# A change to a kernel

A Trainium2 kernel in raw Bass. Each change is traced through the code before it is run; then its result is given, and at the end why.

## The inputs

From the reference program:

~~~python
D_MODEL = 1024
BATCH = 1
SEQ = 1024
DEPTH = 1
A_W = D_MODEL // 2
CONV_A = 31
B_W = D_MODEL // 2
CONV_B = 3
C_HEADS = 8
C_HEAD_DIM = 64
C_W = C_HEADS * C_HEAD_DIM
Q_BLOCK = 128
M_HEADS = 4
M_HEAD_DIM = 64
M_W = M_HEADS * M_HEAD_DIM
MEM_LEN = 256
N_BRANCH = 4
ALPHA = (2.0 * DEPTH) ** 0.25
BETA = (8.0 * DEPTH) ** -0.25
LN_EPS = 1e-5
SPLITS = (
    2 * A_W, A_W,
    B_W, B_W, B_W, B_W,
    C_W, C_W, C_W, C_HEADS, C_W,
    M_W, M_W,
    N_BRANCH * D_MODEL,
)
IN_COLS = sum(SPLITS)
SPLIT_CUTS = tuple(int(c) for c in np.cumsum(SPLITS)[:-1])
kernel_name = 'hybrid_gated_conformer_shortconv_fox_memxattn'
_drawn_inputs = setup_inputs
def setup_inputs(seed: int = 0) -> dict:
    key = jax.random.key(seed)
    ks = jax.random.split(key, 20)
    f32 = jnp.float32
    nrm = lambda k, shape, scale: jax.random.normal(k, shape, f32) * scale
    return {
        'x': nrm(ks[0], (BATCH, SEQ, D_MODEL), 1.0),
        'mem': nrm(ks[1], (BATCH, MEM_LEN, D_MODEL), 1.0),
        'w_in': nrm(ks[2], (DEPTH, D_MODEL, IN_COLS), D_MODEL ** -0.5),
        'b_forget': jax.random.uniform(ks[3], (DEPTH, C_HEADS), f32, 1.0, 5.0),
        'conv_a_w': nrm(ks[4], (DEPTH, CONV_A, A_W), CONV_A ** -0.5),
        'conv_a_b': nrm(ks[5], (DEPTH, A_W), 0.02),
        'ln_a_g': 1.0 + nrm(ks[6], (DEPTH, A_W), 0.05),
        'ln_a_b': nrm(ks[7], (DEPTH, A_W), 0.02),
        'conv_b_w': nrm(ks[8], (DEPTH, CONV_B, B_W), CONV_B ** -0.5),
        'w_kv_mem': nrm(ks[9], (DEPTH, D_MODEL, 2 * M_W), D_MODEL ** -0.5),
        'mem_ln_g': 1.0 + nrm(ks[10], (D_MODEL,), 0.05),
        'mem_ln_b': nrm(ks[11], (D_MODEL,), 0.02),
        'p_a': nrm(ks[12], (DEPTH, A_W, D_MODEL), BETA * A_W ** -0.5),
        'p_b': nrm(ks[13], (DEPTH, B_W, D_MODEL), BETA * B_W ** -0.5),
        'p_c': nrm(ks[14], (DEPTH, C_W, D_MODEL), BETA * C_W ** -0.5),
        'p_m': nrm(ks[15], (DEPTH, M_W, D_MODEL), BETA * M_W ** -0.5),
        'w_out': nrm(ks[16], (DEPTH, D_MODEL, D_MODEL), BETA * D_MODEL ** -0.5),
        'ln_g': 1.0 + nrm(ks[17], (DEPTH, D_MODEL), 0.05),
        'ln_b': nrm(ks[18], (DEPTH, D_MODEL), 0.02),
    }
def setup_inputs(seed=0):
    import zlib
    import numpy as np
    out = dict(_drawn_inputs(seed))
    spreads = {}
    factors = {'mem': 5.878,
     'b_forget': 188.16,
     'conv_a_b': 64.0,
     'ln_a_g': 200.0,
     'ln_a_b': 200.0,
     'w_kv_mem': 5.636,
     'mem_ln_g': 8.0,
     'mem_ln_b': 22.44,
     'p_m': 5.514,
     'ln_b': 2.909,
     'conv_a_w': 2.865,
     'conv_b_w': 8.0,
     'p_b': 8.0,
     'p_c': 64.0}
    for name, (base, spread) in spreads.items():
        noise = np.random.default_rng([zlib.crc32(name.encode()), seed]).standard_normal(out[name].shape)
        drawn = base * np.exp(spread * noise) if base else spread * noise
        out[name] = __import__('jax').numpy.asarray(drawn.astype(out[name].dtype))
    for name, factor in factors.items():
        out[name] = (out[name] * factor).astype(out[name].dtype)
    return out
~~~

## The kernel

This version passes the check below. Parts that the changes do not touch are left out, as marked.

~~~python
from contextlib import ExitStack
import concourse.bass as bass
from concourse import mybir
F32 = mybir.dt.float32
F32R = mybir.dt.float32r
ACT = mybir.ActivationFunctionType
ALU = mybir.AluOpType
AX = mybir.AxisListType
P = 128
BIG = 1.0e30
def hybrid_mixer(nc, xT, x, mem, w_in, b_forget, conv_a_wT, conv_a_b, ln_a_g, ln_a_b, conv_b_wT,
                 w_kv_mem, mem_ln_g, mem_ln_b, p_a, p_b, p_c, p_m, w_out, ln_g, ln_b, out):
# ... lines 13 to 15 left out
    NT = T // P
# ... lines 17 to 142 left out
    probs = at_("probs", [P, 2, T], F32, 160 * KB)
# ... lines 144 to 206 left out
    rinv = small("rinv", [P, 2, 2])
# ... lines 208 to 221 left out
    with ctx:
# ... lines 223 to 328 left out
        s_ri = sem("row_sum_inverted")
        s_pn = sem("probs_normalised")
# ... lines 331 to 358 left out
        UNITS = 2 * NT
        def batches(i):
            first, last = 1 - i % 2, 2 * (i // 2) + 1
            slots = list(range(first, last + 1))
            return [slots[n:n + 4] for n in range(0, len(slots), 4)]
        TB_HEAD = sum(len(batches(i)) for i in range(NT))
        TB_PAIR = 2 + 2 * TB_HEAD
# ... lines 366 to 401 left out
        def _(sp):
# ... lines 403 to 484 left out
            def bias_row(c, a):
                sp.wait_ge(s_sp, UNITS * c + NT * (a + 1))
# ... lines 487 to 580 left out
        def _(pe):
# ... lines 582 to 749 left out
            def scores(c, u):
                un, a, i = UNITS * c, u // NT % 2, u % NT
                if u % NT == 0:
                    pe.wait_ge(s_stkl, STK_PAIR * c + STK_HEAD * (u // NT + 1))
                if u > 0:
                    pe.wait_ge(s_sp, un + u)
# ... lines 756 to 763 left out
            def turn(c, u):
                i = u % NT
                top = 2 * (i // 2) + 1
                pe.wait_ge(s_pn, UNITS * c + u + 1)
                for n, slots in enumerate(batches(i)):
# ... lines 769 to 771 left out
                    for q, slot in enumerate(slots):
                        kt = top - slot
                        mm = nc.tensor.transpose(pt[:, x_ % 2, q * P:(q + 1) * P],
                                                 probs[:, u % 2, kt * P:(kt + 1) * P], ident[:, :])
# ... lines 776 to 798 left out
            def pair(c, last):
                s = 4 * c
                for u in range(UNITS):
# ... lines 802 to 805 left out
                    if u == 0 and c:
                        weigh(c - 1, UNITS // 2 - 1)
                    turn(c, u)
                    if u + 2 < UNITS or not last:
# ... lines 810 to 853 left out
            TB, PV, UN = TB_PAIR * CT, PV_PAIR * CT, UNITS * CT
# ... lines 855 to 880 left out
            weigh(CT - 1, UNITS // 2 - 1)
            for w in range(2 * NT):
                m_fill(PER * w, PER * w + 5)
                pe.wait_ge(s_pn, UN + w + 1)
                pe.wait_ge(s_tlo, TB + w - 1)
                for q in range(2 * MT):
                    mm = nc.tensor.transpose(pt[:, w % 2, q * P:(q + 1) * P],
                                             probs[:, w % 2, q * P:(q + 1) * P], ident[:, :])
# ... lines 889 to 946 left out
        def _(act):
            def x_hi(n, dst, src):
                nc.scalar.activation(dst, src, ACT.Copy).then_inc(s_xbh, 1)
            def w_hi_make(j):
# ... lines 951 to 959 left out
                nc.scalar.activation(ring_hi[:, j % RING, :, :], w_src(u, p), ACT.Copy).then_inc(s_rhi, 1)
            def copy(u, p):
# ... lines 962 to 965 left out
                nc.scalar.activation(dst[:, :], src, ACT.Copy).then_inc(s_copy, 1)
# ... lines 967 to 972 left out
            def tanh_first(u):
# ... lines 974 to 983 left out
                nc.scalar.activation(dst[:, 1, HALF:T], src[:, 1, HALF:T], ACT.Tanh, scale=0.5).then_inc(s_tanh, 1)
            def tanh_rest(u):
# ... lines 986 to 988 left out
                op = nc.scalar.activation(dst[:, 1, 0:HALF], bank_x(u), ACT.Tanh, scale=0.5)
                if PAIRS[u][0] in ("a_v", "g"):
                    op.then_inc(s_xfree[u % 2], 1)
                nc.scalar.activation(dst[:, 0, :], src[:, 0, :], ACT.Tanh, scale=0.5).then_inc(s_tanh, 1)
            def conv_first(ct):
# ... lines 994 to 999 left out
                for h in range(2):
                    nc.scalar.activation(po[:, h, :], glu[:, ct, h * HALF:(h + 1) * HALF], ACT.Identity,
                                         scale=cwa[:, ct, 0:1], bias=cab[:, ct:ct + 1]).then_inc(s_conv0, 1)
            def mean_hi():
                act.wait_ge(s_lsum, CT - 1)
                act.wait_ge(s_zst, 64)
                nc.scalar.activation(ln_hi[0][:, :], ln_sum[:, :], ACT.Copy).then_inc(s_lmh, 1)
# ... lines 1007 to 1009 left out
            def var_hi():
                act.wait_ge(s_qsum, CT - 1)
                nc.scalar.activation(ln_hi[1][:, :], ln_sum[:, :], ACT.Copy).then_inc(s_lmh, 1)
            def affine(ct):
                act.wait_ge(s_an, ct + 1)
                nc.scalar.activation(glu[:, ct, PAD_A:WA], glu[:, ct, PAD_A:WA], ACT.Identity,
                                     scale=lag[:, ct:ct + 1], bias=lab[:, ct:ct + 1]).then_inc(s_ag, 1)
            def a_tanh(ct):
# ... lines 1018 to 1020 left out
                nc.scalar.activation(slot[3][:, ct % 2, :], glu[:, ct, PAD_A:WA], ACT.Tanh, scale=0.5).then_inc(s_at, 1)
            def split_w(sh, j, nk=KT, free=True):
# ... lines 1023 to 1025 left out
                for k in pieces(nk):
                    nc.scalar.activation(w_hi[:, j % 2, k, :], w_raw[:, j % 2, k, :], ACT.Copy).then_inc(s_whi, 1)
            def first_hi_make(e):
                act.wait_ge(s_we[e], 16)
                nc.scalar.activation(first_w(e)[0], first_src(e), ACT.Copy).then_inc(s_ehi, 1)
            def first_tanh(g):
                act.wait_ge(s_grp, g + 1)
                nc.scalar.activation(slot[0][:, g % 2, g // 4 * HALF:(g // 4 + 1) * HALF], bank(g), ACT.Tanh,
                                     scale=0.5).then_inc(s_tanh0, 1)
            for k in range(KH):
                act.wait_ge(s_x11[k], 48)
                x_hi(k + 1, xT_hi[:, 0, k, :], r11[:, k, :])
                for n in range(2 * k, 2 * k + 2):
                    nc.scalar.activation(first_rows(n)[0], first_rows(n)[2], ACT.Copy).then_inc(s_ehi, 1)
# ... lines 1040 to 1066 left out
            for u in range(2, NP):
                name, pair_i = PAIRS[u]
                for i, p in enumerate(ORDER):
# ... lines 1070 to 1074 left out
                    if i == 0:
                        if PAIRS[u - 1][0] == "b_h":
                            for n in range(2):
# ... lines 1078 to 1080 left out
                                nc.scalar.activation(slot[1][:, n, :], slot[0][:, n, :], ACT.Identity,
                                                     scale=cwb[:, ct, 2:3]).then_inc(s_b0, 1)
# ... lines 1083 to 1094 left out
                            op = nc.scalar.activation(slot[2][:, 0, h * HALF:(h + 1) * HALF], po[:, h, :], ACT.Sqrt,
                                                      bias=eps[:, 0:1])
                        op.then_inc(s_sd, 1)
                    if u == AG0 and i < CT:
                        affine(i)
                        a_tanh(i)
                    if (u, i) == (AG0 + 1, 2):
                        act.wait_ge(s_rlo, NQ)
                        split_w(0, 0, free=False)
                    if (u, i) == (AG0 + 1, 5):
                        act.wait_ge(s_x12, 16)
                        act.wait_ge(s_sg, 2 * 2 + 2)
                        act.wait_ge(s_xfree[0], NP // 2 - 1)
                        nc.scalar.activation(xT_hi[:, 1, 0:KH, :], x12_raw[:, :, :], ACT.Copy).then_inc(s_x12h, 1)
                    if p == 3 and (u, p) in TANH_NO:
                        tanh_first(u)
                    if p == 4 and (u, p) in TANH_NO:
                        tanh_rest(u)
                    if p == 4 and name == "b_c":
                        act.wait_ge(s_prod, j + 1)
                        act.wait_ge(s_sum, SUM_NO[u, 3])
                        nc.scalar.activation(slot[0][:, 1, 0:HALF], bank_x(u), ACT.Copy).then_inc(s_xfree[0], 1)
            def evac_half(s, bank, h, func, scale):
                act.wait_ge(s_pj, 2 * s + h + 1)
                if h == 0:
                    act.wait_ge(s_pjfree, 2 * s)
                nc.scalar.activation(xt[:, h * HALF:(h + 1) * HALF], pj[:, bank, :], func, scale=scale).then_inc(s_xt, 1)
            act.wait_ge(s_wf, 16)
            act.wait_ge(s_wfs, 1)
            nc.scalar.activation(wf_stack[:, :, 0:HEADS], wf_raw[:, :, :], ACT.Copy).then_inc(s_fa, 1)
            split_w(0, 1, free=False)
            act.wait_ge(s_ms, MT)
            act.wait_ge(s_fix, 1)
            nc.scalar.activation(rstd[:, 0:MT], mv[:, :, 1], ACT.Sqrt, bias=eps[:, 0:1]).then_inc(s_mr, 1)
            for h in range(2):
                act.wait_ge(s_f, h + 1)
                nc.scalar.activation(f_l[:, h * HALF:(h + 1) * HALF], po[32:32 + HEADS, h, :],
                                     ACT.Copy).then_inc(s_fa, 1)
            act.wait_ge(s_fv, 1)
            nc.scalar.activation(f_abs[:, :], f_z[:, :], ACT.Abs).then_inc(s_fa, 1)
            act.wait_ge(s_fa, 4)
            nc.scalar.activation(f_e[:, :], f_abs[:, :], ACT.Exp, scale=-1.0).then_inc(s_fa, 1)
            act.wait_ge(s_fv, 2)
            nc.scalar.activation(f_l[:, :], f_u[:, :], ACT.Ln).then_inc(s_fa, 1)
            act.wait_ge(s_fa, 6)
            nc.scalar.activation(f_r[:, :], f_l[:, :], ACT.Exp, scale=-1.0).then_inc(s_fa, 1)
            split_w(1, 0)
            for c in range(MP):
                act.wait_ge(s_kv, c + 1)
                for a in range(2):
                    b, o = DH * a, DH * (1 - a)
                    for r in (b, o):
                        op = nc.scalar.activation(km_hi[r:r + DH, 2 * c + a, :], po[b:b + DH, c, 0:MEM], ACT.Copy)
                    op.then_inc(s_kvh, 1)
            act.wait_ge(s_zs, 2 * CT)
            for m in range(MT):
                act.wait_ge(s_kv, MP + m + 1)
                nc.scalar.activation(vm_stack[:, m, :, 0, :],
                                     pt[:, m, 0:M_W].rearrange("p (h d) -> p h d", d=DH), ACT.Copy).then_inc(s_kvh, 1)
            def raw_half(s, h, dst, scale):
                act.wait_ge(s_pj, 2 * s + h + 1)
                nc.scalar.activation(dst[:, h * HALF:(h + 1) * HALF], pj[:, h, :], ACT.Copy,
                                     scale=scale).then_inc(s_pjfree, 1)
            def out_shift(a, n, count, first=False):
                b, o = DH * a, DH * (1 - a)
                act.wait_ge(s_pv, count + 1)
                if not first:
                    act.wait_ge(s_oadd, count)
                nc.scalar.activation(otmp[b:b + DH, :], po[o:o + DH, n % 2, 0:2 * P], ACT.Copy).then_inc(s_osh, 1)
            def q_hi(a, src, dst):
                b = DH * a
                nc.scalar.activation(dst[b:b + DH, a, :], src[b:b + DH, :], ACT.Copy).then_inc(s_stkh, 1)
            def k_hi(a, halves=range(2)):
                b = DH * a
                for half in halves:
                    r = DH * (a ^ half)
                    nc.scalar.activation(k_stack_hi[r:r + DH, a, :], k_raw[b:b + DH, :], ACT.Copy).then_inc(s_stkh, 1)
            def exp(c, u):
                i = u % NT
                act.wait_ge(s_sp, UNITS * c + u + 1)
# ... lines 1175 to 1180 stand in the diff
                    act.wait_ge(s_tb, TB_PAIR * c + tb_before(u) + n + 1)
                    if i % 2 == 0 and n == 0 and u > 0:
                        act.wait_ge(s_pv, PV_PAIR * c + u // 2)
                    nc.scalar.activation(
                        pT_hi[:, slots[0]:slots[-1] + 1, (i % 2) * P:(i % 2 + 1) * P],
                        pt[:, (tb_before(u) + n) % 2, 0:len(slots) * P].rearrange("p (k q) -> p k q", q=P),
                        ACT.Copy).then_inc(s_thi, 1)
            def pair(c, last):
                s = 4 * c
                for k in range(UNITS):
                    if k == 1 and c:
                        out_shift(1, UNITS // 2 - 1, PV_PAIR * c - 1)
                    if k:
                        turned_hi(c, k - 1)
                        if k + 1 < UNITS or not last:
                            exp(c, k + 1)
                    if k == 1:
                        for b in range(2):
                            act.wait_ge(s_tb, TB_PAIR * c + b + 2)
                            nc.scalar.activation(v_stack[:, :, 4 * b:4 * b + 4, 0, :].rearrange("p a k d -> p k a d"),
                                                 pt[:, 1 - b, :].rearrange("p (k a d) -> p k a d", k=4, a=2),
                                                 ACT.Copy).then_inc(s_thi, 1)
                    if k % 2 and k > 1:
                        n = k // 2 - 1
# ... lines 1205 to 1210 stand in the diff
                            act.wait_ge(s_pjfree, 8 * c + 8)
                            q_hi(a, q_raw, q_stack)
                        if k == kk and not last:
                            act.wait_ge(s_pjfree, 8 * c + 10)
                            k_hi(a, range(2 - a))
                    h = k // 2 % 2 ^ 1
                    if k in (2, 4):
                        raw_half(s + 3, h, q_raw, QSCALE)
                    if k in (6, 8):
                        raw_half(s + 4, h, k_raw, QSCALE if last else 1.0)
                    if k in (10, 12) and not last:
                        raw_half(s + 5, h, v_raw, 0.5)
                    if last and k in (10, 12):
                        evac_half(s + 5, k // 2 - 5, k // 2 - 5, ACT.Tanh, 0.5)
                    if k == 14:
                        evac_half(s + 6, 0, 0, ACT.Tanh, 0.5)
# ... lines 1227 to 1232 stand in the diff
            act.wait_ge(s_zst, 16 * 2 * CT)
            act.wait_ge(s_pjfree, 2)
            q_hi(0, q_raw, q_stack)
            act.wait_ge(s_pjfree, 4)
            k_hi(0)
            q_hi(1, q_raw, q_stack)
            k_hi(1)
# ... lines 1240 to 1245 stand in the diff
            def mexp(w):
                act.wait_ge(s_sp, UN + w + 1)
                if w >= 2:
                    act.wait_ge(s_tb, TB + w - 1)
                for a in range(2):
                    op = nc.scalar.activation(probs[:, w % 2, a * MEM:(a + 1) * MEM],
                                              pj[:, 2 + w % 2, a * MEM:(a + 1) * MEM], ACT.Exp,
                                              bias=rmin[:, w % 2, a:a + 1], accum_out=rsum[:, w % 2, a:a + 1])
                op.then_inc(s_e, 1)
            def mturned_hi(w):
                act.wait_ge(s_tb, TB + w + 1)
                if w % 2 == 0:
                    act.wait_ge(s_pv, PV + w)
                nc.scalar.activation(pT_hi[:, 0:2 * MT, (w % 2) * P:(w % 2 + 1) * P],
                                     pt[:, w % 2, :].rearrange("p (k q) -> p k q", q=P), ACT.Copy).then_inc(s_thi, 1)
            mexp(0)
            out_shift(1, UNITS // 2 - 1, PV - 1)
            act.wait_ge(s_zld, 16 * CT)
            act.wait_ge(s_pv, PV)
            def m_shift(g):
                act.wait_ge(s_pv, PV + 2 * g + 2)
                act.wait_ge(s_oadd, PV + 2 * g)
                for a in range(2):
                    b, o = DH * a, DH * (1 - a)
                    nc.scalar.activation(otmp[b:b + DH, :], po[o:o + DH, 0, a * 2 * P:(a + 1) * 2 * P],
                                         ACT.Copy).then_inc(s_osh, 1)
            def za_make(k):
                nc.scalar.activation(za_hi[k][:, :], za_raw[k][:, :], ACT.Copy).then_inc(s_zh, 1)
            za_make(0)
            za_make(1)
            for w in range(2 * NT):
                if w:
                    mturned_hi(w - 1)
                if w + 1 < 2 * NT:
                    mexp(w + 1)
                for s, h in M_ENDS.get(w, ()):
                    evac_half(s, h, h, ACT.Tanh, 0.5)
                for s in M_SPLITS.get(w, ()):
                    split_w(s // 2, s % 2, p_k(s))
                if w % 2 == 0 and w:
                    m_shift(w // 2 - 1)
                if w in (2, 3):
                    if w == 2:
                        act.wait_ge(s_dm, 1 + UNITS * CT)
                    q_hi(w - 2, k_raw, q_stack1)
                if w == 0:
                    za_make(2)
                    za_make(3)
                if w in (6, 7):
                    if w == 6:
                        act.wait_ge(s_zcd, 16 * CT)
                    for k in (2 * w - 12, 2 * w - 11):
                        nc.scalar.activation(zb_hi[:, k, :], zb_raw[:, k, :], ACT.Copy).then_inc(s_zh, 1)
                if w in (11, 12):
                    if w == 11:
                        act.wait_ge(s_zpre, CT)
                        act.wait_ge(s_pj, 2 * S_OF[BR_A, DT - 1] + 2)
                    for k in (2 * w - 22, 2 * w - 21):
                        nc.scalar.activation(z_hi[:, k, :], z_raw[:, k, :], ACT.Copy).then_inc(s_zh, 1)
                if w == 13:
                    act.wait_ge(s_zpre, CT + 1)
                    nc.scalar.activation(zm_hi[:, 0, :], zm_raw[:, 0, :], ACT.Copy).then_inc(s_zh, 1)
            mturned_hi(2 * NT - 1)
            m_shift(NT - 1)
            act.wait_ge(s_zpre, CT + MP)
            nc.scalar.activation(zm_hi[:, 1, :], zm_raw[:, 1, :], ACT.Copy).then_inc(s_zh, 1)
            def merged_hi_make(k):
                if k < 2:
                    act.wait_ge(s_addm, ADDM_NO[S_OF[BR_M, k]])
                else:
                    act.wait_ge(s_add, ADD_NO[S_OF[BR_C, k]])
                nc.scalar.activation(merged_hi[:, k, :], merged[:, k, :], ACT.Copy, scale=0.5).then_inc(s_gh, 1)
            def wout_hi_make(k):
                act.wait_ge(s_wo[k], 16)
                if k == KT - 1:
                    act.wait_ge(s_pj, 2 * S_OF[BR_M, DT - 1] + 2)
                nc.scalar.activation(wout_hi[k][:, :], wout_raw[k][:, :], ACT.Copy).then_inc(s_woh, 1)
            for s in range(S_P + IN_M + 2, S_END):
                split_w(s // 2, s % 2, p_k(s))
                if s >= S_END - 4:
# ... lines 1326 to 1332 left out
                nc.scalar.activation(rstd[:, t % 2:t % 2 + 1], mv[:, t % 2, 1:2], ACT.Sqrt,
                                     bias=eps[:, 0:1]).then_inc(s_osd, 1)
        @block.gpsimd
        def _(pool):
            def lo_make(j):
                u, p = SEQ[j]
                pool.wait_ge(s_rhi, j + 1)
                nc.gpsimd.tensor_tensor(ring_lo[:, j % RING, :, :], w_src(u, p), ring_hi[:, j % RING, :, :],
                                        ALU.subtract).then_inc(s_rlo, 1)
            def s_make(u, n):
                a11, a12, a21, a22 = w_src(u, 1), w_src(u, 2), w_src(u, 7), w_src(u, 4)
                s1 = w_src(u, 5)
                if n == 1:
                    if u > 2:
                        pool.wait_ge(s_rlo, SLOT_OF[u - 1, 5] + 1)
                        pool.wait_ge(s_sadd, S_NO[u - 1, 2])
                    pool.wait_ge(s_wp[u % 2], w_count(u))
                    dst, in0, in1, op = s1, a21, a22, ALU.add
                elif n == 3:
                    pool.wait_ge(s_sadd, S_NO[u, 1])
                    dst, in0, in1, op = a21, a11, a21, ALU.subtract
                elif n == 2:
                    pool.wait_ge(s_sadd, S_NO[u, 3])
                    pool.wait_ge(s_rlo, SLOT_OF[u, 1] + 1)
                    dst, in0, in1, op = a11, s1, a11, ALU.subtract
                else:
                    pool.wait_ge(s_sadd, S_NO[u, 2])
                    pool.wait_ge(s_rlo, SLOT_OF[u, 2] + 1)
                    dst, in0, in1, op = a12, a12, a11, ALU.subtract
                nc.gpsimd.tensor_tensor(dst, in0, in1, op).then_inc(s_sadd, 1)
            nc.gpsimd.memset(ident[:, :], 0.0).then_inc(s_cst, 1)
            pool.wait_ge(s_cst, 1)
            nc.gpsimd.affine_select(out=ident[:, :], in_=ident[:, :], compare_op=ALU.not_equal, fill=1.0, base=0,
                                    pattern=[[-1, P]], channel_multiplier=1).then_inc(s_cst, 1)
            nc.gpsimd.memset(ones_ln[:, :].bitcast(mybir.dt.uint32), (127 - (A_W.bit_length() - 1)) << 23
                             ).then_inc(s_cst, 1)
            for n in range(2 * KH):
                pool.wait_ge(s_ehi, n + 1)
                nc.gpsimd.tensor_tensor(first_rows(n)[1], first_rows(n)[2], first_rows(n)[0],
                                        ALU.subtract).then_inc(s_elo, 1)
            for e in range(4, 8):
                pool.wait_ge(s_ehi, KH + e + 1)
                nc.gpsimd.tensor_tensor(first_w(e)[1], first_src(e), first_w(e)[0], ALU.subtract).then_inc(s_elo, 1)
            for u in range(2, NP):
                for p in ORDER:
                    if p == 1:
                        s_make(u, 1)
                        s_make(u, 3)
                    lo_make(SLOT_OF[u, p])
                    if p == 1:
                        s_make(u, 2)
                    if p == 2:
                        s_make(u, 4)
            def split_w(s, j, nk=KT):
                for e, k in enumerate(pieces(nk)):
                    pool.wait_ge(s_whi, 2 * s + e + 1)
                    nc.gpsimd.tensor_tensor(w_lo[:, j % 2, k, :], w_raw[:, j % 2, k, :], w_hi[:, j % 2, k, :],
                                            ALU.subtract).then_inc(s_wlo, 1)
            pool.wait_ge(s_sum, SUM_NO[NP - 1, 2])
            split_w(0, 0)
            pool.wait_ge(s_sum, SUM_NO[NP - 1, 3])
            split_w(1, 1)
            pool.wait_ge(s_prod, NQ)
            nc.gpsimd.memset(f_one[:, :], 1.0).then_inc(s_fone, 1)
            pool.wait_ge(s_lvm, 1)
            nc.gpsimd.memset(maskc[:, :], 0.0).then_inc(s_bd, 1)
            pool.wait_ge(s_bd, 1)
            nc.gpsimd.affine_select(out=maskc[:, :], in_=maskc[:, :], compare_op=ALU.is_ge, fill=-BIG, base=0,
                                    pattern=[[-1, P]], channel_multiplier=1).then_inc(s_bd, 1)
            pool.wait_ge(s_bd, 2)
            def diag_bias(c, u):
                a, i = u // NT % 2, u % NT
                if i == 0:
                    pool.wait_ge(s_bias[a], 16 * (c + 1 + u // UNITS))
                pool.wait_ge(s_dm, UNITS * c + u)
                nc.gpsimd.tensor_tensor(bdiag[:, u % 2, :], bias[:, a, i * P:(i + 1) * P], maskc[:, :],
                                        ALU.add).then_inc(s_bd, 1)
            split_w(2, 2)
            pool.wait_ge(s_bias[0], 16)
            for u in range(2):
# ... lines 1413 to 1441 stand in the diff
            def add_back(s):
                br, dt = TILE[s]
                pool.wait_ge(s_pjfree, 2 * s + 2)
                if br == BR_C:
                    pool.wait_ge(s_add, ADD_NO[S_OF[BR_B, dt]])
                    if dt >= 2:
                        pool.wait_ge(s_addm, ADDM_NO[S_OF[BR_M, dt]])
                nc.gpsimd.tensor_tensor(merged[:, dt, :], merged[:, dt, :], gate_at[gate_home[s]][:, :],
                                        ALU.add).then_inc(s_add, 1)
            for s in range(S_P, S_END + 2):
                if s < S_END:
                    split_w(s, s, p_k(s))
                if s - 2 in ADD_NO:
                    add_back(s - 2)
        @block.vector
        def _(dve):
            def hs(h):
                return slice(h * HALF, (h + 1) * HALF)
            def sum_home(u):
                name = PAIRS[u][0]
                if name in ("g", "a_gate"):
                    return slot[u % 2]
                return {"a_v": slot[0], "a_u": slot[1], "b_c": slot[0], "b_h": slot[1], "b_gate": slot[0],
                        "b_b": slot[3]}[name]
            def result(u, p):
                dst = sum_home(u)
                dve.wait_ge(s_prod, SLOT_OF[u, p] + 1)
                if p == 2:
                    if u in (2, 4):
                        dve.wait_ge(s_glu, u + 2)
                    if u == 4:
                        dve.wait_ge(s_xfree[1], 1)
                    if PAIRS[u][0] == "b_gate":
                        dve.wait_ge(s_bt, 4 * PAIRS[u][1] + 4)
                    if PAIRS[u][0] == "b_b":
                        dve.wait_ge(s_sg, 2 * PAIRS[u][1] + 2)
                        dve.wait_ge(s_xfree[0], u // 2)
                    if u in (8, G0):
                        dve.wait_ge(s_zs, (u - 4) // 2)
                    if u >= G0 + 2:
                        dve.wait_ge(s_gst[u % 2], 16 * ((u - G0) // 2))
                    dve.wait_ge(s_copy, COPY_NO[u, 1])
                    out_, in0, in1 = dst[:, 0, 0:HALF], bank_y(u), cp1[:, :]
                elif p == 7:
                    dve.wait_ge(s_copy, COPY_NO[u, 5])
                    out_, in0, in1 = dst[:, 1, HALF:T], bank_x(u), cp5[:, :]
                else:
                    dve.wait_ge(s_copy, COPY_NO[u, 6])
                    out_, in0, in1 = dst[:, 0, HALF:T], bank_z(u), cp6[:, :]
                nc.vector.tensor_tensor(out_, in0, in1, ALU.add).then_inc(s_sum, 1)
            def x_lo(n, dst, src, hi):
                dve.wait_ge(s_xbh, n)
                nc.vector.tensor_tensor(dst, src, hi, ALU.subtract).then_inc(s_xbl, 1)
            def glu_part(u, part):
                n0 = 2 * PAIRS[u][1]
                dst = glu[:, n0:n0 + 2, PAD_A:WA]
                dve.wait_ge(s_tanh, TANH_NO[u - 1, 4])
                if part == 0:
                    dve.wait_ge(s_sum, SUM_NO[u, 3])
                    nc.vector.scalar_tensor_tensor(out=dst[:, 0, :], in0=slot[0][:, 0, :], scalar=1.0, in1=slot[1][:, 0, :],
                                                   op0=ALU.add, op1=ALU.mult).then_inc(s_glu, 1)
                elif part == 1:
                    dve.wait_ge(s_sum, SUM_NO[u, 7])
                    nc.vector.scalar_tensor_tensor(out=dst[:, 1, HALF:T], in0=slot[0][:, 1, HALF:T], scalar=1.0,
                                                   in1=slot[1][:, 1, HALF:T], op0=ALU.add,
                                                   op1=ALU.mult).then_inc(s_glu, 1)
                else:
                    dve.wait_ge(s_prod, SLOT_OF[u, 4] + 1)
                    nc.vector.scalar_tensor_tensor(out=dst[:, 1, 0:HALF], in0=slot[0][:, 1, 0:HALF], scalar=1.0,
                                                   in1=bank_x(u), op0=ALU.add, op1=ALU.mult).then_inc(s_xfree[1], 1)
            def conv_op(ct, k):
                n, h = 1 + k // 2, k % 2 if k < CONV_OPS - 2 else 1 - k % 2
                acc = po[:, h, :]
                src = glu[:, ct, n + h * HALF:n + (h + 1) * HALF]
                if k < 2:
                    dve.wait_ge(s_conv0, 2 * ct + h + 1)
                elif k < CONV_OPS - 2:
                    dve.wait_ge(s_conv, CONV_OPS * ct + k - 1)
                else:
                    dve.wait_ge(s_conv, CONV_OPS * ct + k)
                nc.vector.scalar_tensor_tensor(out=acc if n < PAD_A else src, in0=src, scalar=cwa[:, ct, n:n + 1], in1=acc,
                                               op0=ALU.mult, op1=ALU.add).then_inc(s_conv, 1)
            def silu_gate(u, part):
# ... lines 1525 to 1527 left out
                if part == 0:
                    dve.wait_ge(s_sum, SUM_NO[u, 3])
                    nc.vector.scalar_tensor_tensor(out=src[:, 0, :], in0=th[:, 0, :], scalar=1.0, in1=src[:, 0, :],
                                                   op0=ALU.add, op1=ALU.mult).then_inc(s_sg, 1)
                elif part == 1:
                    nc.vector.scalar_tensor_tensor(out=src[:, 1, HALF:T], in0=th[:, 1, HALF:T], scalar=1.0,
                                                   in1=src[:, 1, HALF:T], op0=ALU.add, op1=ALU.mult).then_inc(s_sg, 1)
                else:
                    nc.vector.scalar_tensor_tensor(out=src[:, 1, 0:HALF], in0=th[:, 1, 0:HALF], scalar=1.0,
                                                   in1=bank_x(u), op0=ALU.add, op1=ALU.mult
                                                   ).then_inc(s_xfree[u % 2], 1)
            def a_z(u, n):
# ... lines 1540 to 1547 left out
                nc.vector.scalar_tensor_tensor(out=dst, in0=dst, scalar=0.25, in1=glu[:, 2 * (u - AG0) + n, PAD_A:WA],
                                               op0=ALU.mult, op1=ALU.mult).then_inc(s_zs, 1)
# ... lines 1550 to 1568 left out
            def first_glu(g):
# ... lines 1570 to 1572 left out
                nc.vector.scalar_tensor_tensor(out=glu[:, g % 2, PAD_A + h * HALF:PAD_A + (h + 1) * HALF],
                                               in0=slot[0][:, g % 2, h * HALF:(h + 1) * HALF], scalar=1.0, in1=bank(g),
                                               op0=ALU.add, op1=ALU.mult).then_inc(s_glu, 1)
# ... lines 1576 to 1582 left out
            nc.vector.tensor_scalar(cwa[:, :, :], cwa[:, :, :], 0.5, None, ALU.mult).then_inc(s_cwa, 1)
            first_glu(6)
            first_glu(7)
            for u in range(2, NP):
                name, pair_i = PAIRS[u]
                before = PAIRS[u - 1][0]
                for i, p in enumerate(ORDER):
# ... lines 1590 to 1594 left out
                    if name == "b_h" and p == 7:
                        dve.wait_ge(s_sum, SUM_NO[u, 7])
                        nc.vector.tensor_tensor(slot[0][:, 1, HALF:T], slot[0][:, 1, HALF:T], slot[1][:, 1, HALF:T],
                                                ALU.mult).then_inc(s_bp, 1)
                    if name == "b_h" and p == 3:
                        dve.wait_ge(s_sum, SUM_NO[u, 3])
                        nc.vector.tensor_tensor(slot[0][:, 0, :], slot[0][:, 0, :], slot[1][:, 0, :],
                                                ALU.mult).then_inc(s_bp, 1)
                    if name == "b_h" and p == 4:
                        dve.wait_ge(s_prod, j + 1)
                        dve.wait_ge(s_xfree[0], u // 2)
                        nc.vector.tensor_tensor(slot[0][:, 1, 0:HALF], slot[0][:, 1, 0:HALF], bank_x(u),
                                                ALU.mult).then_inc(s_xfree[1], 1)
                    if before == "b_h" and i in (1, 2):
                        for n in range(2):
# ... lines 1610 to 1615 left out
                            nc.vector.scalar_tensor_tensor(out=slot[1][:, n, i:T], in0=slot[0][:, n, 0:T - i],
                                                           scalar=cwb[:, ct, 2 - i:3 - i], in1=slot[1][:, n, i:T],
                                                           op0=ALU.mult, op1=ALU.add).then_inc(s_bt, 1)
# ... lines 1619 to 1621 left out
                    if name == "b_b" and p == 7:
                        dve.wait_ge(s_sum, SUM_NO[u, 7])
                        dve.wait_ge(s_bt, 4 * pair_i + 4)
                        nc.vector.tensor_tensor(slot[3][:, 1, HALF:T], slot[3][:, 1, HALF:T], slot[1][:, 1, HALF:T],
                                                ALU.mult).then_inc(s_bz, 1)
                    if name == "b_b" and p == 3:
                        dve.wait_ge(s_sum, SUM_NO[u, 3])
                        nc.vector.tensor_tensor(slot[3][:, 0, :], slot[3][:, 0, :], slot[1][:, 0, :],
                                                ALU.mult).then_inc(s_bz, 1)
                        dve.wait_ge(s_bz, 2 * pair_i + 2)
                        dve.wait_ge(s_sg, 2 * pair_i + 2)
                        nc.vector.scalar_tensor_tensor(out=slot[3][:, 0, :], in0=slot[3][:, 0, :], scalar=0.5,
                                                       in1=slot[0][:, 0, :], op0=ALU.mult, op1=ALU.mult
                                                       ).then_inc(s_zs, 1)
                    if name == "b_b" and p == 4:
                        dve.wait_ge(s_prod, j + 1)
                        nc.vector.tensor_tensor(slot[3][:, 1, 0:HALF], bank_x(u), slot[1][:, 1, 0:HALF],
                                                ALU.mult).then_inc(s_xfree[1], 1)
                        dve.wait_ge(s_xfree[1], u // 2)
                        dve.wait_ge(s_xfree[0], u // 2)
                        nc.vector.scalar_tensor_tensor(out=slot[3][:, 1, :], in0=slot[3][:, 1, :], scalar=0.5,
                                                       in1=slot[0][:, 1, :], op0=ALU.mult, op1=ALU.mult
# ... lines 1644 to 1679 left out
                    if u == AG0 and i < CT:
                        dve.wait_ge(s_rs, 4)
                        v = glu[:, i, PAD_A:WA]
                        nc.vector.tensor_tensor(v, v, slot[2][:, 1, :], ALU.mult).then_inc(s_an, 1)
                    if u == AG0 and i >= 2 and i - 2 < CT:
# ... lines 1685 to 1687 left out
                        nc.vector.scalar_tensor_tensor(out=v, in0=slot[3][:, ct % 2, :], scalar=1.0, in1=v, op0=ALU.add,
                                                       op1=ALU.mult).then_inc(s_as, 1)
# ... lines 1690 to 1706 left out
            def raw_evac(s, j, dst, scale=None):
                for h in range(2):
                    dve.wait_ge(s_pj, 2 * s + h + 1)
                    if scale is None:
                        nc.vector.tensor_copy(dst[:, hs(h)], pj[:, 2 * (j % 2) + h, :]).then_inc(s_pjfree, 1)
                    else:
                        nc.vector.tensor_scalar(dst[:, hs(h)], pj[:, 2 * (j % 2) + h, :], scale, None,
                                                ALU.mult).then_inc(s_pjfree, 1)
# ... lines 1715 to 1723 left out
            nc.vector.reciprocal(rinv[:, 0, :], rstd[:, 0:MT]).then_inc(s_mr, 1)
            dve.wait_ge(s_mr, 2)
            for m in range(MT):
                nc.vector.tensor_scalar(mem_sb[:, m, :], mem_sb[:, m, :], mv[:, m, 0:1], rinv[:, 0, m:m + 1],
                                        ALU.subtract, ALU.mult).then_inc(s_mn, 1)
# ... lines 1729 to 1735 left out
            for m in range(MT):
                for kb in range(KT // 4):
                    dve.wait_ge(s_mt, n + 1)
                    for k in range(4):
                        kk = 4 * kb + k
                        op = nc.vector.tensor_scalar(memT[:, kk, m * P:(m + 1) * P], pt[:, n % 2, k * P:(k + 1) * P],
                                                     memg[:, kk:kk + 1], memb[:, kk:kk + 1], ALU.mult, ALU.add)
# ... lines 1743 to 1752 left out
            nc.vector.scalar_tensor_tensor(out=f_e[:, :], in0=f_e[:, :], scalar=-1.0, in1=f_r[:, :],
                                           op0=ALU.mult, op1=ALU.mult).then_inc(s_fv, 1)
            dve.wait_ge(s_fv, 4)
            nc.vector.tensor_tensor(f_l[:, :], f_l[:, :], f_e[:, :], ALU.add).then_inc(s_fv, 1)
            nc.vector.tensor_scalar(f_z[:, :], f_z[:, :], -1.0, 0.0, ALU.mult, ALU.max).then_inc(s_fv, 1)
# ... lines 1758 to 1761 left out
            nc.vector.tensor_tensor_scan(negcum[:, :], f_one[:, :], f_l[:, :], 0.0, ALU.mult,
# ... lines 1763 to 1776 left out
            def gate_half(h, dst, xt_count):
                dve.wait_ge(s_xt, xt_count + h + 1)
                nc.vector.scalar_tensor_tensor(out=dst[:, hs(h)], in0=xt[:, hs(h)], scalar=1.0, in1=pj[:, h, :],
                                               op0=ALU.add, op1=ALU.mult).then_inc(s_pjfree, 1)
# ... lines 1781 to 1790 left out
            def biased(c, u):
                a, i = u // NT % 2, u % NT
                un, tb = UNITS * c, TB_PAIR * c
                dve.wait_ge(s_s, un + u + 1)
                dve.wait_ge(s_bd, 2 + un + u + 1)
                if i == 0:
                    dve.wait_ge(s_bias[a], 16 * (c + 1 + u // UNITS))
# ... lines 1798 to 1802 left out
                nc.vector.tensor_tensor_reduce(probs[:, u % 2, d], sc[:, d], bdiag[:, u % 2, :], -1.0, BIG,
                                               ALU.add, ALU.min, mn).then_inc(s_dm, 1)
                dve.wait_ge(s_dm, 1 + un + u + 1)
                if i:
                    nc.vector.tensor_tensor_reduce(probs[:, u % 2, 0:i * P], sc[:, 0:i * P], bias[:, a, 0:i * P],
# ... lines 1808 to 1811 left out
            def invert(c, u):
                un = UNITS * c
                dve.wait_ge(s_e, un + u + 1)
                nc.vector.reciprocal(rinv[:, u % 2, 0:1], rsum[:, u % 2, 0:1]).then_inc(s_ri, 1)
# ... lines 1816 to 1824 left out
            def pair(c, last):
# ... lines 1826 to 1829 left out
                for k in range(1, UNITS):
                    if k + 1 < UNITS or not last:
# ... lines 1832 to 1840 left out
                    if k + 1 < UNITS or not last:
                        invert(c, k + 1)
                    if k == 1 and c:
                        out_add(1, UNITS // 2 - 1, zc(UNITS // 2 - 1, c - 1), PV_PAIR * c - 1)
# ... lines 1845 to 1850 left out
                    if k in (11, 12) and not last:
                        k_lo(0, k - 11, stk + k - 9)
                    if k == 15 and last:
                        q_lo(1, q_raw, q_stack, stk + 2)
                    h = k // 2 % 2 ^ 1
                    if k in (10, 12) and last:
                        gate_half(h, v_raw, 2 * c)
                    if k == 14:
                        gate_half(0, sg, 2 * c + 2 * last)
# ... lines 1860 to 1862 left out
                turned_lo(c, UNITS - 1)
                if not last:
                    biased(c, UNITS + 1)
                gate_half(1, sg, 2 * c + 2 * last)
                if not last:
                    invert(c, UNITS + 1)
# ... lines 1869 to 1889 left out
            TB, PV, UN = TB_PAIR * CT, PV_PAIR * CT, UNITS * CT
            def mmax(w):
# ... lines 1892 to 1895 left out
                nc.vector.tensor_scalar(rmin[:, w % 2, :], rmin[:, w % 2, :], -1.0, None, ALU.mult).then_inc(s_sp, 1)
            def mnormalise(w):
                dve.wait_ge(s_e, UN + w + 1)
                nc.vector.reciprocal(rinv[:, w % 2, :], rsum[:, w % 2, :]).then_inc(s_ri, 1)
                dve.wait_ge(s_ri, UN + w + 1)
                for a in range(2):
                    op = nc.vector.tensor_scalar(probs[:, w % 2, a * MEM:(a + 1) * MEM],
                                                 probs[:, w % 2, a * MEM:(a + 1) * MEM],
                                                 rinv[:, w % 2, a:a + 1], None, ALU.mult)
                op.then_inc(s_pn, 1)
# ... lines 1906 to 1918 left out
            def mgate(m, gate):
                dve.wait_ge(s_oadd, PV + NT * (m + 1))
                nc.vector.scalar_tensor_tensor(out=zm_raw[:, m, :], in0=zm_raw[:, m, :], scalar=0.5, in1=gate[:, :],
                                               op0=ALU.mult, op1=ALU.mult).then_inc(s_zpre, 1)
            def p_half(s, h, b):
# ... lines 1924 to 1931 left out
                nc.vector.scalar_tensor_tensor(out=dst, in0=gate, scalar=1.0, in1=bank(b), op0=ALU.add,
                                               op1=ALU.mult).then_inc(s_pjfree, 1)
# ... lines 1934 to 1940 left out
            def merged_rest(k):
                dve.wait_ge(s_gh, k + 1)
                nc.vector.scalar_tensor_tensor(out=merged_lo[:, k, :], in0=merged[:, k, :], scalar=0.5,
                                               in1=merged_hi[:, k, :], op0=ALU.mult, op1=ALU.subtract).then_inc(s_gl, 1)
# ... lines 1945 to 1950 left out
            out_add(1, UNITS // 2 - 1, z_raw[:, CT - 1, T - 2 * P:T], PV - 1)
# ... lines 1952 to 1996 left out
            for t in range(NT):
# ... lines 1998 to 2001 left out
                for h in range(2):
                    dve.wait_ge(s_out_pj, 2 * t + h + 1)
                    nc.vector.scalar_tensor_tensor(out=y_tok[:, q, hs(h)], in0=x_tok[:, q, hs(h)], scalar=ALPHA,
                                                   in1=bank((2 * t + h + 4) % 8), op0=ALU.mult,
# ... lines 2006 to 2014 left out
                nc.vector.reciprocal(rinv[:, q, 0:1], rstd[:, q:q + 1]).then_inc(s_ors, 1)
                nc.vector.scalar_tensor_tensor(out=y_tok[:, q, :], in0=y_tok[:, q, :], scalar=mv[:, q, 0:1],
                                               in1=lng_b[:, :], op0=ALU.subtract, op1=ALU.mult).then_inc(s_t1, 1)
                dve.wait_ge(s_ors, t + 1)
                dve.wait_ge(s_t1, t + 1)
                for part in ((hs(0), hs(1)) if t == NT - 1 else (slice(0, D),)):
                    nc.vector.scalar_tensor_tensor(out=y_tok[:, q, part], in0=y_tok[:, q, part], scalar=rinv[:, q, 0:1],
                                                   in1=lnb_b[:, part], op0=ALU.mult, op1=ALU.add).then_inc(s_yo, 1)
# ... lines 2023 to 2046 left out
~~~

## The check

Each version is built for the chip and then run in the instruction-level simulator with its race detector on. The run must end, and the outputs must be finite and agree with the reference within bounds. A version can fail by a data race, a semaphore race, a deadlock, NaN or inf, wrong values, a read of memory that it has not written, or a refusal by the build. The simulator fills memory that was never written with NaN and refuses most reads of bytes that still belong to an earlier tile.

## Change 1, to the kernel above

~~~diff
--- before.py
+++ after.py
@@ -1175,6 +1175,11 @@
                 nc.scalar.activation(probs[:, u % 2, 0:(i + 1) * P], probs[:, u % 2, 0:(i + 1) * P], ACT.Exp,
                                      scale=-1.0, bias=rmin[:, u % 2, 1:2],
                                      accum_out=rsum[:, u % 2, 0:1]).then_inc(s_e, 1)
+            def normalise(c, u):
+                i = u % NT
+                act.wait_ge(s_ri, UNITS * c + u + 1)
+                nc.scalar.activation(probs[:, u % 2, 0:(i + 1) * P], probs[:, u % 2, 0:(i + 1) * P], ACT.Copy,
+                                     scale=rinv[:, u % 2, 0:1]).then_inc(s_pn, 1)
             def turned_hi(c, u):
                 i = u % NT
                 for n, slots in enumerate(batches(i)):
@@ -1205,6 +1210,8 @@
                         out_shift(n // (NT // 2), n, PV_PAIR * c + n, first=c + n == 0)
                     if k % 4 == 0:
                         split_w(2 * c, 4 + k // 4)
+                    if k and (k + 1 < UNITS or not last):
+                        normalise(c, k + 1)
                     for a, kq, kk in ((0, 9, 10), (1, 14, 15)):
                         if k == kq:
                             act.wait_ge(s_s, UNITS * c + NT * (a + 1))
@@ -1227,6 +1234,7 @@
                 turned_hi(c, UNITS - 1)
                 if not last:
                     exp(c, UNITS + 1)
+                    normalise(c, UNITS + 1)
                 evac_half(s + 6, 1, 1, ACT.Tanh, 0.5)
                 if not last:
                     k_hi(1, range(1, 2))
@@ -1240,6 +1248,8 @@
             split_w(1, 1)
             exp(0, 0)
             exp(0, 1)
+            normalise(0, 0)
+            normalise(0, 1)
             for c in range(CT):
                 pair(c, c == CT - 1)
             TB, PV, UN = TB_PAIR * CT, PV_PAIR * CT, UNITS * CT
@@ -1413,29 +1423,18 @@
                 nc.gpsimd.tensor_tensor(bdiag[:, u, :], bias[:, 0, u * P:(u + 1) * P], maskc[:, :],
                                         ALU.add).then_inc(s_bd, 1)
             split_w(3, 3)
-            def normalise(c, u):
-                un, i = UNITS * c, u % NT
-                pool.wait_ge(s_ri, un + u + 1)
-                nc.gpsimd.tensor_scalar(probs[:, u % 2, 0:(i + 1) * P], probs[:, u % 2, 0:(i + 1) * P],
-                                        rinv[:, u % 2, 0:1], None, ALU.mult).then_inc(s_pn, 1)
             def pair(c, last):
                 for k in range(UNITS):
                     if k + 2 < UNITS or not last:
                         diag_bias(c, k + 2)
-                    if k and (k + 1 < UNITS or not last):
-                        normalise(c, k + 1)
                     if k % 4 == 0:
                         split_w(4 * c + 4 + k // 4, 4 + k // 4)
                     if k == 2 and c:
                         z_product(c - 1)
-                if not last:
-                    normalise(c, UNITS + 1)
             def z_product(c):
                 pool.wait_ge(s_oadd, PV_PAIR * (c + 1))
                 pool.wait_ge(s_pjfree, 8 * c + 14)
                 nc.gpsimd.tensor_tensor(z_raw[:, c, :], z_raw[:, c, :], sg[:, :], ALU.mult).then_inc(s_zpre, 1)
-            normalise(0, 0)
-            normalise(0, 1)
             for c in range(CT):
                 pair(c, c == CT - 1)
             z_product(CT - 1)
~~~

### Trace

1. Hunks in order.
   - ACT gains `normalise(c, u)`: wait `s_ri`, Copy over `probs[:, u % 2, 0:(i+1)*P]` with `scale=rinv[:, u % 2, 0:1]`, increment `s_pn`.
   - ACT `pair` calls `normalise(c, k + 1)` after `split_w`.
   - The ACT tail of a non-last pair calls `normalise(c, UNITS + 1)` between `exp(c, UNITS + 1)` and `evac_half(s + 6, 1, 1, ...)`.
   - The ACT prologue gains `normalise(0, 0)` and `normalise(0, 1)`.
   - Pool loses the definition and all matching calls, with their `s_ri` waits.

2. Constants: T=1024, so NT=8 and UNITS=16. C_W=512 gives four pairs, CT=4 (the passing code uses CT as the pair count). Pairs 0, 1 and 2 are non-last.

3. Is the new operand legal? Probs is F32 in SBUF, and `rinv[:, u % 2, 0:1]` is a [128,1] pointer scale, which the Trainium skill lists as an ACTIVATE operand. Copy with `scale` replaces a multiply by the same value. The range (i+1)*128 equals the one `exp` wrote. Operand and arithmetic are in order.

4. Is ACT's read of probs after its own `exp` ordered? `exp` increments `s_e`; DVE `invert` does `dve.wait_ge(s_e, un + u + 1)` and then increments `s_ri`; the Copy waits on `s_ri`. That chain covers both probs and `rinv`. The reader is PE's `turn`, with `pe.wait_ge(s_pn, UNITS * c + u + 1)`.

5. Is the `s_pn` count unchanged? Prologue 2; pair 0 gives units 2..16 for k=1..15 and unit 17 in the tail, total 18. Pair 1 then gives its units 2..17. The last pair gives k=1..14, units 2..15. Total 2+16+16+16+14=64=UNITS*CT, after which `mnormalise` continues from UN. All ACT increments are in program order, so the count stands.

6. First trips. Prologue: exp 0, exp 1, then waits `s_ri` 1 and 2. The DVE calls for units 0 and 1 lie in omitted lines, so their order cannot be checked. At k=1, c=0: ACT does `turned_hi(0,0)`, `exp(0,2)`, the v_stack copies, then waits `s_ri>=3`. DVE's `invert(c, k + 1)` comes in the same trip and needs `s_e>=3`, already supplied by that exp. No printed circular wait.

7. Middle trip k=14, c=0: `normalise(0,15)` waits `s_ri>=16`, and afterwards ACT runs `evac_half(s + 6, 0, 0, ...)`. On DVE, `invert(0,15)` precedes `gate_half(0, sg, ...)`. The gate needs `s_xt>=1`, coming after ACT's normalise, but the invert does not depend on the gate. This trip advances. At k=15, `invert(0,16)` brings `s_ri` to 17 after gate 0 has its increment.

8. Tail of pair 0: do the two queues still agree? ACT order is `turned_hi(0,15)`, `exp(0,17)`, `normalise(0,17)`, `evac_half(6,1,1)`. The normalise waits `s_ri >= 0+17+1 = 18`. DVE order is `turned_lo(c, UNITS - 1)`, `biased(c, UNITS + 1)`, `gate_half(1, sg, 2 * c + 2 * last)`, and only then `invert(c, UNITS + 1)`. With c=0 and last false, the gate executes `dve.wait_ge(s_xt, xt_count + h + 1)` = `s_xt>=2`.

9. Who supplies the second `s_xt`? `evac_half` increments `s_xt` once per call. In pair 0 the k in (10, 12) evacuations run only when `last`; k=14 supplies 1, and the tail call supplies 2. That tail call now stands behind `normalise(0,17)`. Nothing else printed increments `s_xt`, and the gate's count 2*c agrees with two evacuations per earlier pair.

10. Who supplies `s_ri` 18? Inverts for units 0..16 give 17; the eighteenth is `invert(0,17)`, behind the gate on DVE. So ACT waits at `s_ri>=18` for DVE, and DVE waits at `s_xt>=2` for ACT. Both queues are FIFO and each waiting instruction holds those behind it. The cycle closes for every timing. Previously the Pool queue held this `s_ri` wait, so ACT could reach the evacuation.

11. Remaining places. Pool's `split_w` still waits `s_whi`, and `diag_bias` still waits `s_dm`; dropping normalise removes only `s_ri` waits there. `z_product` reads neither probs nor rinv. Overwrite protection for probs in `biased` is in omitted lines, but PE's read of each unit still comes after `s_pn`.

12. Weighing: data ordering and counts hold, and the one fault found is the ACT/DVE cycle at the end of pair 0, certain on every schedule. The forecast is that ACT stops at `normalise(0, 17)`, DVE at `gate_half(1, sg, 0)`, and the run never ends.

Verdict before the run: it deadlocks (chance of passing: 3 in 100).

### Result

The version deadlocked.

~~~text
DeadlockException: Deadlock detected!
simulate(): machine quiescent with 40 timeline(s) still parked — deadlock:
  core 0 I-10454: parked on SemWait { wait: SyncWait { sync_type: semaphore, id: 182, ant_name: Some("w_hi_made"), wait_mode: sem_ge_imm, wait_value: Some(17), wait_reg: None }, receive_overhead_ns: 35 }
  core 0 I-12075: parked on SemWait { wait: SyncWait { sync_type: semaphore, id: 186, ant_name: Some("xt_written"), wait_mode: sem_ge_imm, wait_value: Some(2), wait_reg: None }, receive_overhead_ns: 7 }
  core 0 I-377: parked on SemWait { wait: SyncWait { sync_type: semaphore, id: 183, ant_name: Some("w_lo_made"), wait_mode: sem_ge_imm, wait_value: Some(18), wait_reg: None }, receive_overhead_ns: 0 }
  core 0 I-4360: parked on SemWait { wait: SyncWait { sync_type: semaphore, id: 214, ant_name: Some("pT_lo_made"), wait_mode: sem_ge_imm, wait_value: Some(27), wait_reg: None }, receive_overhead_ns: 29 }
[cut]
~~~

## Trying a fix

Steps 8 to 10 found it: `xt_written` at 2 is DVE's `gate_half(1, sg, 0)`. ACT's `s_ri` wait for 18 is not in the cut message. The tail `evac_half` must precede the tail `normalise`; in the loop, `invert` already precedes the gates.

~~~diff
--- before.py
+++ after.py
@@ -1235,7 +1235,7 @@
                 if not last:
                     exp(c, UNITS + 1)
-                    normalise(c, UNITS + 1)
                 evac_half(s + 6, 1, 1, ACT.Tanh, 0.5)
                 if not last:
+                    normalise(c, UNITS + 1)
                     k_hi(1, range(1, 2))
             act.wait_ge(s_zst, 16 * 2 * CT)
~~~

The tail evacuation now raises `s_xt` to 2 before ACT waits for `s_ri` at 18, so DVE passes the gate and runs `invert(0, 17)`. Pairs 1 and 2 follow the same order, and the 64 increments of `s_pn` are unchanged. `k_hi` still follows `normalise`, but DVE's invert comes before any printed use of it. The remaining risk is a left-out PE or DVE wait, or a second fault in later pairs that the first one hid; a pass is the likelier outcome. Chance of passing: 88 in 100.

The patched version passed the check.

The pass confirms that `s_xt` reaches 2 and `invert(0, 17)` follows, and that no second fault was hidden in the later pairs; the patched version was not run on a chip. The patch cures the fault and keeps the move to ACT. It gives up issuing the tail `normalise` ahead of the tanh evacuation, and the tail `k_hi` still waits behind it. Calling DVE's tail `invert(c, UNITS + 1)` before `gate_half(1, sg, 2 * c + 2 * last)` would break the printed cycle too; that was not run.

## Why change 1 failed

The deciding rule comes from the code: two in-order streams each wait for an increment queued behind the other's wait. Before the change the `s_ri` wait stood in Pool's queue, so ACT's tail evacuation never depended on the invert. The Trainium skill's PSUM page makes ScalarE and VectorE strict FIFO, so a chip would hang too (not run).

The trace in hindsight. Steps 8 to 10 decided it and hold, as does the `s_pn` total of step 5. The result settles that the prologue and the k loop of pair 0 do get through, which step 6 had left open because DVE's calls for units 0 and 1 are left out. Step 11 rested on left-out lines for the overwrite guard of `probs` in `biased`; the patched version raises no race there in the simulator, which says nothing of the chip.

To carry over. When a block with a wait moves to another engine's queue, list what that queue issues behind the wait, and check that the engine supplying the awaited increment does not first need one of those items, above all in the tail, where call order differs from the loop body.
